# A change to a kernel

A Trainium2 kernel in Tile. Each change is traced through the code before it is run; then its result is given, and at the end why.

## The inputs

From the reference program:

~~~python
D_MODEL = 1024
BATCH = 1
SEQ = 1024
DEPTH = 1
DEC_BATCH = 8
DEC_SEQ = 4
PAST_LEN = 2048
PAGE_SIZE = 128
N_HEADS = 8
N_KV_HEADS = 2
HEAD_DIM = 64
GQA_GROUP = N_HEADS // N_KV_HEADS
ATTN_WIDTH = N_HEADS * HEAD_DIM
KV_WIDTH = N_KV_HEADS * HEAD_DIM
WINDOW = 128
CHUNK = 128
N_GATE_GROUPS = 4
GMLP_WIDTH = D_MODEL - ATTN_WIDTH
GROUP_CH = GMLP_WIDTH // N_GATE_GROUPS
PROJ_WIDTH = ATTN_WIDTH + 2 * KV_WIDTH + 2 * GMLP_WIDTH
D_FF = 2816
RMS_EPS = 1e-6
FFN_RESIDUAL = 0.5
kernel_name = "hymba_gmlp_swa_sink_macaron_step"
_first_inputs = setup_inputs
_narrow_inputs = setup_inputs
~~~

The reference program's inputs, by name, type and shape:

~~~text
x_prompt: float32 [1, 1024, 1024]
x_sample: float32 [8, 4, 1024]
cache_k: float32 [1, 8, 128, 2, 64]
cache_v: float32 [1, 8, 128, 2, 64]
ffn1_norm: float32 [1, 1024]
ffn1_w_gate: float32 [1, 1024, 2816]
ffn1_w_up: float32 [1, 1024, 2816]
ffn1_w_down: float32 [1, 2816, 1024]
mix_norm: float32 [1, 1024]
w_in: float32 [1, 1024, 1792]
attn_sinks: float32 [1, 8]
gmlp_v_norm: float32 [1, 4, 128]
gmlp_w_spatial: float32 [1, 4, 128, 128]
gmlp_b_spatial: float32 [1, 4, 128]
attn_out_norm: float32 [1, 512]
gmlp_out_norm: float32 [1, 512]
w_out: float32 [1, 1024, 1024]
ffn2_norm: float32 [1, 1024]
ffn2_w_gate: float32 [1, 1024, 2816]
ffn2_w_up: float32 [1, 1024, 2816]
ffn2_w_down: float32 [1, 2816, 1024]
final_norm: float32 [1024]
~~~

## The kernel

This version passes the check below. Parts that the changes do not touch are left out, as marked.

~~~python
from collections import deque
from contextlib import ExitStack
import numpy as np
import concourse.bass as bass
import concourse.tile as tile
from concourse import bacc, mybir
from concourse.bass_utils import run_bass_kernel_spmd
from concourse.masks import make_identity
F32 = mybir.dt.float32
F32R = mybir.dt.float32r
BF16 = mybir.dt.bfloat16
I32 = mybir.dt.int32
AF = mybir.ActivationFunctionType
ALU = mybir.AluOpType
AX = mybir.AxisListType
PSUM = bass.MemoryType.PSUM
D = 1024
NF = 22
NP = 11
NT = 1056
H = 528
PC = 264
T = [H, H]
T0 = [0, H]
HPIECES = [[(h, 0, PC), (h, PC, PC)] for h in range(2)]
DOUBLES = [list(range(p, min(p + 2, NP))) for p in range(0, NP, 2)]
NEG = 1.0e30
RATE = [0.5, 0.67, 0.7, 0.5]
ON_POOL = {0: (), 1: (), 2: (2, 5)}
STEPS = [(1, 5, 0, 2), (1, 0, 1, 1), (1, 2, 1, 1)]
LAT = {"rstd": 9.0, "gate": 14.7, "qk": 8.5, "pt": 2.5, "gelu": 7.2, "squares": 7.6, "sample": 12, "burst": 6.5, "keys": 9.6, "norm": 6.5, "factors": 10}
GELU_A = 0.044715 ** 0.5
GELU_C = 0.7978845608028654
def build(nc, tc, ctx, A):
    dbl = ctx.enter_context(tc.tile_pool(name="dbl", bufs=30))
    gp = ctx.enter_context(tc.tile_pool(name="g", bufs=4))
    wp = ctx.enter_context(tc.tile_pool(name="w", bufs=8))
    cp = ctx.enter_context(tc.tile_pool(name="c", bufs=1))
    tp = ctx.enter_context(tc.tile_pool(name="tmp", bufs=9))
    sp = ctx.enter_context(tc.tile_pool(name="small", bufs=4))
    dram = ctx.enter_context(tc.tile_pool(name="dram", bufs=1, space=bass.MemoryType.DRAM))
    psum = ctx.enter_context(ExitStack())
    def psum_pool(banks):
        nonlocal ps
        psum.close()
        ps = psum.enter_context(tc.tile_pool(name=f"ps{banks}", bufs=8 // banks, space=PSUM, reuse_waits="tile"))
    ps = None
    psum_pool(1)
    V, S, G, PE = nc.vector, nc.scalar, nc.gpsimd, nc.tensor
    load = nc.sync.dma_start
    def dtile(nm, shape=(128, 2, H), dt=F32):
        return dbl.tile(list(shape), dt, tag="d", name=nm)
    def gtile(nm, shape=(128, 2, H)):
        return gp.tile(list(shape), F32, tag="g", name=nm)
    def tmp(nm, dt=F32):
        return tp.tile([128, H], dt, tag="tmp", name=nm)
    def pst(nm):
        return ps.tile([128, 512], F32, tag="ps", name=nm)
    def pst2(nm):
        t = ps.tile([128, 2, 512], F32, tag="ps", name=nm)
        return t[:, :, :PC]
    def halves(x):
        return x.rearrange("p (j n) -> p j n", j=2)
    def small(nm, n=4, p=128):
        return sp.tile([p, n], F32, tag=f"s_{nm}", name=nm, bufs=1 if nm[0] == "s" else 2 if nm[0] == "g" else 3)
    class Quad:
        def __init__(self, nm, n, dt=F32, t=None):
            self.t = t or [dtile(f"{nm}{i}", dt=dt) for i in range(n // 2)]
        def __call__(self, k, o, n):
            return self.t[k // 2][:, k % 2, o:o + n]
    ones = cp.tile([128, 128], F32, name="ones")
    V.memset(ones, 1.0)
    ident = cp.tile([128, 128], F32, name="ident")
    make_identity(nc, ident[:])
    gains = cp.tile([128, 44], F32, name="gains")
    rst = cp.tile([128, NT], F32, name="rst")
    def raw_load(src, n=1024):
        raw = wp.tile([128, 1024], F32, tag="raw", name="raw", bufs=6)
        load(raw[:, :n], src)
        return raw
    def wtile(nm, shape=(128, 2, 512)):
        return wp.tile(list(shape), F32R, tag="w", name=nm)
    def wload(src, lo_on=None):
        raw = raw_load(src)
        hi, lo = wtile("whi", (128, 1024)), wtile("wlo", (128, 1024))
        S.copy(hi, raw)
        (lo_on or V).tensor_sub(lo, raw, hi.bitcast(F32))
        return hi, lo
    def wsplit(src):
        w = wtile("wb")
        S.copy(w[:, 0], src)
        V.tensor_sub(w[:, 1], src, w[:, 0].bitcast(F32))
        return w
    def mm3(p, n, w, xh, xl, ks, o, wcol=lambda k: k * 128):
        last = 3 * len(ks) - 1
        for i, k in enumerate(ks):
            for j, (a, b) in enumerate(((0, xh), (0, xl), (1, xh))):
                c = wcol(k)
                PE.matmul(p[:, :n], lhsT=w[a][:, c:c + 128], rhs=b(k, o, n), start=(3 * i + j == 0), stop=(3 * i + j == last))
    def tiny_rsqrt(a, n):
        b, c = small("gr", 5)[:, :n], small("gt", 5)[:, :n]
        V.tensor_scalar(c.bitcast(I32), a.bitcast(I32), 1, None, op0=ALU.arith_shift_right)
        V.tensor_scalar(b.bitcast(I32), c.bitcast(I32), -1, 0x5F3759DF, op0=ALU.mult, op1=ALU.add)
        for i in range(3):
            V.tensor_mul(c, b, b)
            V.scalar_tensor_tensor(c, c, -0.5, a, op0=ALU.mult, op1=ALU.mult)
            V.scalar_tensor_tensor(a if i == 2 else b, c, 1.5, b, op0=ALU.add, op1=ALU.mult)
    def rstd(acc, o, n, mul, eps, put):
        full, rest = n // 128, n % 128
# ... lines 110 to 129 left out
        yield 1.0, 1
    def squares(acc, x, o, n, first, add=None, on=None):
        s = acc[:, o:o + n] if first else tmp("sq")[:, :n]
        if on is None:
            S.activation(s, x, AF.Square)
        else:
            on.tensor_mul(s, x, x)
        if not first:
            (add or G).tensor_add(acc[:, o:o + n], acc[:, o:o + n], s)
    class Prep:
        def __init__(self, X, g0, plan):
            self.X, self.g0, self.plan = X, g0, plan
            self.hi, self.lo, self.acc = [None] * 2, [None] * 2, [None] * 2
            self.units, self.wait, self.gen, self.known = [0, 0], [[], []], [None] * 2, [False] * 2
        def split(self, h, k):
            n = T[h]
            if self.hi[h] is None:
                self.hi[h] = Quad(f"xh{h}", 8, F32R)
                self.lo[h] = Quad(f"xl{h}", 8, F32R)
            x, hi = self.X[h](k, 0, n), self.hi[h](k, 0, n)
            g = gains[:, self.g0 + k:self.g0 + k + 1]
            i = S.activation(hi, x, AF.Copy, scale=g)
            V.scalar_tensor_tensor(self.lo[h](k, 0, n), x, g, hi.bitcast(F32), op0=ALU.mult, op1=ALU.subtract)
            return i
        def square(self, h, k, add=None, on=None):
            first = self.acc[h] is None
            if first:
                self.acc[h] = tmp("acc")
            squares(self.acc[h], self.X[h](k, 0, T[h]), 0, T[h], first, add, on)
        def chunk(self, h, k):
            self.split(h, k)
            self.square(h, k)
        def evac(self, h, fn):
            self.units[h] += 1
            self.wait[h].append(fn)
            for hh in self.plan.get(sum(self.units), ()):
                if self.gen[hh] is None:
                    self.gen[hh] = self.factors(hh)
                next(self.gen[hh])
            for hh in range(2):
                if self.known[hh]:
                    for f in self.wait[hh]:
                        f()
                    self.wait[hh] = []
        def factors(self, h):
            def put(p, o):
                t = T0[h] + o
                S.copy(rst[:, t:t + p.shape[-1]], p)
            g = rstd(self.acc[h], 0, T[h], 1.0 / D, 1e-6, put)
            yield next(g)
            y = next(g)
            self.known[h] = True
            yield y
    def rs(h, o, n):
        return rst[:, T0[h] + o:T0[h] + o + n]
    class Blocks:
        def __init__(self, src, parts=None):
            self.w, self.src = {}, src
            if parts is None:
                self.r1, self.r2 = raw_load(src[:, :1024]), raw_load(src[:, 1024:])
            else:
                self.r1, self.r2 = (wp.tile([128, 1024], F32, tag="raw", name="raw", bufs=6) for _ in range(2))
                self.load(*parts)
        def load(self, *parts):
            for q in parts:
                load((self.r1, self.r2)[q // 2][:, q % 2 * 512:q % 2 * 512 + 512], self.src[:, q * 512:(q + 1) * 512])
        def plain(self, *which):
            for k in which:
                self.w[k] = wsplit({"22": self.r1[:, :512], "11": self.r1[:, 512:], "21": self.r2[:, :512], "12": self.r2[:, 512:]}[k])
            return self.w
        def first_sums(self):
            a11, a21 = self.r1[:, 512:], self.r2[:, :512]
            s13 = wp.tile([128, 1024], F32, tag="raw", name="s13", bufs=6)
            V.tensor_add(s13.rearrange("p (j n) -> p j n", j=2), self.r1.rearrange("p (j n) -> p j n", j=2), a21.unsqueeze(1).to_broadcast([128, 2, 512]))
            V.tensor_add(a21, s13[:, :512], a11)
            return s13, a21
        def sums(self):
            a22, a11, a21, a12 = self.r1[:, :512], self.r1[:, 512:], self.r2[:, :512], self.r2[:, 512:]
            self.w["a"] = wsplit(a11)
            s13, a21 = self.first_sums()
            self.w["s2"] = wsplit(a21)
            self.w["s1"] = wsplit(s13[:, :512])
            self.w["s3"] = wsplit(s13[:, 512:])
            self.w["12"] = wsplit(a12)
            self.w["22"] = wsplit(a22)
            s4 = tmp("s4")[:, :512]
            V.tensor_add(s4, a21, a12)
            self.w["s4"] = wsplit(s4)
            return self
    def operands(X, g0):
        b = {(i, j): [X[j].t[2 * i + kk] for kk in range(2)] for i in range(2) for j in range(2)}
        out = {}
        def norm(i, j):
            for kk in range(2):
                for c in range(2):
                    x, k = b[i, j][kk][:, c], 4 * i + 2 * kk + c
                    V.scalar_tensor_tensor(x, x, gains[:, g0 + k:g0 + k + 1], rs(j, 0, H), op0=ALU.mult, op1=ALU.mult)
        def split(nm, src):
            out[nm] = []
            for kk in range(2):
                hi, lo = dtile("th", dt=F32R), dtile("tl", dt=F32R)
                S.copy(hi, src[kk])
                V.tensor_sub(lo, src[kk], hi.bitcast(F32))
                out[nm].append((hi, lo))
        def each(f):
            for kk in range(2):
                f(kk)
        b11, b12, b21, b22 = b[0, 0], b[0, 1], b[1, 0], b[1, 1]
        norm(0, 0)
        split("a", b11)
        norm(0, 1)
        each(lambda kk: V.tensor_sub(b11[kk], b11[kk], b12[kk]))
        split("s1", b11)
        norm(1, 1)
        each(lambda kk: V.scalar_tensor_tensor(b11[kk], b11[kk], -1.0, b22[kk], op0=ALU.mult, op1=ALU.subtract))
        split("s2", b11)
        each(lambda kk: V.tensor_sub(b12[kk], b22[kk], b12[kk]))
        split("s3", b12)
        norm(1, 0)
        split("12", b21)
        each(lambda kk: V.scalar_tensor_tensor(b21[kk], b11[kk], -1.0, b21[kk], op0=ALU.mult, op1=ALU.subtract))
        split("22", b21)
        split("s4", b22)
        return out
    ORDER = ["a", "s2", "s3", "s1", "s4", "22", "12"]
    SUMS = [2, 4, 6, 7, 8, 10, 12, 14, 15, 16, 18]
    PLAIN = {"22": 0, "a": 512, "12": 1536}
    def ffn(X, P, wgu, wd, residual, first, done, tail):
        ht = {nm: dram.tile([128, NP, H], F32, name=f"ht_{nm}") for nm in ORDER}
        ws = {nm: dram.tile([128, NP, 512], F32, name=f"ws_{nm}") for nm in ("s1", "s2", "s3", "s4")}
        def put_away(p, ga, gb):
            b11, b12, b21, b22 = ga[:, 1], ga[:, 0], gb[:, 1], gb[:, 0]
            m1, m2, t4 = tmp("m1"), tmp("m2"), tmp("t4")
            V.tensor_sub(m1, b11, b12)
            V.tensor_add(m2, b22, m1)
            V.tensor_sub(t4, m2, b21)
            V.tensor_sub(b12, b22, b12)
            for nm, x in (("a", b11), ("s4", b22), ("12", b21), ("s1", m1), ("s2", m2), ("22", t4), ("s3", b12)):
                load(ht[nm][:, p, :], x)
        plan = deque((nm, q) for nm in ORDER for q in DOUBLES)
        loaded, have = deque(), deque()
        rest = deque((h, i) for j in (0, 2) for h in (1, 0) for i in (j, j + 1))
        def fetch(n):
            for nm, q in [plan.popleft() for _ in range(min(n, len(plan)))]:
                n, p0 = len(q), q[0]
                raw, t = wp.tile([128, 1024], F32, tag="raw", name="raw", bufs=6), dtile("ht")
                src = ws[nm][:, p0:p0 + n, :] if nm in ws else wd[p0:p0 + n, :, PLAIN[nm]:PLAIN[nm] + 512].rearrange("p k n -> k p n")
                tc.keep_in_program_order(load(t[:, :n], ht[nm][:, p0:p0 + n, :]))
                tc.keep_in_program_order(load(raw[:, :n * 512].rearrange("p (a n) -> p a n", a=n), src))
                loaded.append((n, raw, t))
        def split(n):
            for n, raw, t in [loaded.popleft() for _ in range(min(n, len(loaded)))]:
                th, tl = dtile("hh", dt=F32R), dtile("hl", dt=F32R)
                wh, wl = wtile("whi", (128, 1024)), wtile("wlo", (128, 1024))
                S.copy(wh[:, :n * 512], raw[:, :n * 512])
                V.tensor_sub(wl[:, :n * 512], raw[:, :n * 512], wh[:, :n * 512].bitcast(F32))
                S.copy(th[:, :n], t[:, :n])
                V.tensor_sub(tl[:, :n], t[:, :n], th[:, :n].bitcast(F32))
                have.append([((wh, th, i), (wh, tl, i), (wl, th, i)) for i in range(n)])
        def reload():
            if rest:
                h, i = rest.popleft()
                if type(X[h]) is Quad:
                    X[h] = [None] * 4
                X[h][i] = dtile(f"x{h}{i}")
                tc.keep_in_program_order(load(X[h][i], residual(i, h)))
        def sum_down(p):
            b = Blocks(wd[p])
            s13, s2 = b.first_sums()
            s4 = b.r1[:, :512]
            V.tensor_add(s4, s2, b.r2[:, 512:])
            for nm, x in (("s1", s13[:, :512]), ("s3", s13[:, 512:]), ("s2", s2), ("s4", s4)):
                load(ws[nm][:, p, :], x)
        ga, gb = gtile("ga"), gtile("gb")
        raws = [dtile(f"raw_up{i}") for i in range(2)]
        def products(w, h):
            tiles = [(row, j, pst("pg")) for row in range(2) for j in range(2)]
            for k in range(8):
                for row, j, p in tiles:
                    wk, c = w[f"{row + 1}{k // 4 + 1}"], k % 4 * 128
                    for i, (a, b) in enumerate(((0, P.hi), (0, P.lo), (1, P.hi))):
                        PE.matmul(p[:, :PC], lhsT=wk[:, a, c:c + 128], rhs=b[h](k, j * PC, PC), start=(k == 0 and i == 0), stop=(k == 7 and i == 2))
            return [((ga, gb)[row][:, h, j * PC:(j + 1) * PC], raws[row][:, h, j * PC:(j + 1) * PC], j * PC, p[:, :PC]) for row, j, p in tiles]
        def gate(w, h):
            for a, _, o, p in products(w, h):
                src = p
                if not P.known[h]:
                    S.copy(a, p)
                    src = a
                def evac(o=o, a=a, src=src):
                    r = rs(h, o, PC)
                    V.tensor_mul(a, src, r)
                    S.activation(a, a, AF.Silu)
                    V.tensor_mul(a, a, r)
                P.evac(h, evac)
        def up(w, h):
            for a, raw, o, p in products(w, h):
                src = p
                if not P.known[h]:
                    src = raw
                    S.copy(src, p)
                P.evac(h, lambda a=a, src=src: V.tensor_mul(a, src, a))
        for h in range(2):
            gate(first[0], h)
            up(first[1], h)
        pair0 = ga, gb
        psum_pool(2)
        B = operands(X, P.g0)
        units = [(p, m) for p in range(1, NP) for m in range(2)]
        W, st = {}, {}
        def prepare(n):
            if n < len(units):
                W[n] = Blocks(wgu[units[n]]).sums().w
        def mm(ps_, n, nm, start):
            w, b = W[n][nm], B[nm]
            for j in range(2):
                for kk in range(4):
                    for i, (a, c) in enumerate(((0, 0), (0, 1), (1, 0))):
                        PE.matmul(ps_[:, j], lhsT=w[:, a, kk * 128:(kk + 1) * 128], rhs=b[kk // 2][c][:, kk % 2, j * PC:(j + 1) * PC],
                                  start=(start and kk == 0 and i == 0), stop=(kk == 3 and i == 2), skip_group_check=True)
        def keep(nm, p):
            t = tmp(nm)
            S.copy(halves(t), p)
            return t
        def begin(n):
            if n < len(units):
                st[n] = pst2("pa")
                mm(st[n], n, "a", True)
        G_ = {}
        prepare(0)
        begin(0)
        for n, (p, m) in enumerate(units):
            a = st.pop(n)
            s = keep("s", a)
            if m == 0:
                G_[p] = gtile("ga"), gtile("gb")
            ga, gb = G_[p]
            def out(dst, c, t, neg):
                if m == 0:
                    V.tensor_add(halves(dst), c, halves(t))
                    return
                x = tmp("x")
                V.tensor_add(halves(x), c, halves(t))
                if neg:
                    V.scalar_tensor_tensor(dst, x, -1.0, dst, op0=ALU.mult, op1=ALU.mult)
                else:
                    V.tensor_mul(dst, x, dst)
            mm(a, n, "s2", False)
            u = keep("u", a)
            c = pst2("pc")
            mm(c, n, "s1", True)
            mm(a, n, "s3", False)
            v = keep("v", a)
            prepare(n + 1)
            if n == len(units) - 1:
                fetch(2)
            if n == 1:
                put_away(0, *pair0)
            if n in SUMS:
                sum_down(SUMS.index(n))
            out(gb[:, 1], c, v, True)
            b = pst2("pb")
            mm(b, n, "12", True)
            out(ga[:, 0], b, s, False)
            begin(n + 1)
            if n == len(units) - 1:
                split(2)
            mm(a, n, "22", False)
            if m == 0:
                S.activation(halves(gb[:, 0]), a, AF.Silu, scale=-1.0)
                S.activation(gb[:, 1], gb[:, 1], AF.Silu, scale=-1.0)
            else:
                V.scalar_tensor_tensor(halves(gb[:, 0]), a, -1.0, halves(gb[:, 0]), op0=ALU.mult, op1=ALU.mult)
            mm(c, n, "s4", False)
            out(ga[:, 1], c, u, False)
            if m == 0:
                S.activation(ga, ga, AF.Silu)
            else:
                if n == len(units) - 1:
                    fetch(2)
                put_away(p, *G_.pop(p))
            W.pop(n)
        U = [dtile(f"u{i}") for i in range(2)]
        def evacuate(nm, d, p, j0, nj):
            def x(row, h):
                c = 4 * row + d
                return (X[h].t if type(X[h]) is Quad else X[h])[c // 2][:, c % 2, j0 * PC:(j0 + nj) * PC].rearrange("p (j n) -> p j n", j=nj)
            def add(row, col, src, by):
                V.scalar_tensor_tensor(x(row, 2 - col), src, by, x(row, 2 - col), op0=ALU.mult, op1=ALU.add)
                if (nm, row, col) in (("s1", 1, 2), ("s4", 0, 2), ("22", 1, 1), ("12", 0, 1)):
                    done(2 - col, j0, nj, 4 * row + d)
            p = p[:, :nj]
            u = halves(U[d // 2][:, d % 2])
            if nm == "a":
                S.copy(u, p)
                add(0, 1, p, 0.5)
            elif nm == "s2":
                V.tensor_sub(u, u, p)
                add(0, 2, u, 0.5)
            elif nm == "s3":
                V.tensor_add(u, u, p)
                add(1, 1, u, -0.5)
                add(1, 2, u, -0.5)
            elif nm == "s1":
                add(1, 2, p, -0.5)
                add(0, 2, p, 0.5)
            else:
                add(*{"s4": (0, 2, p, 0.5), "22": (1, 1, p, -0.5), "12": (0, 1, p, 0.5)}[nm])
        for nm in ORDER:
            late = tail and nm == ORDER[-1]
            if nm == "s1":
                X[:] = [Quad(f"x{h}", 8, t=X[h]) for h in range(2)]
            sizes = [1, 1, 4] if late else [1, 1, 1, 1, 2]
            for bi, size in enumerate(sizes):
                while (plan or loaded) and len(have) < size + 2 and len(have) < 4:
                    split(1)
                    fetch(1)
                    reload()
                ops = [o for _ in range(size) for o in have.popleft()]
                if bi == 0:
                    ps_ = [None] * 4
                end = bi == len(sizes) - 1
                if late and end:
                    tail()
                for j0, nj in ((0, 1), (1, 1)) if late and end else ((0, 2),):
                    for d in range(4):
                        if ps_[d] is None:
                            ps_[d] = pst2("pd")
                        for j in range(j0, j0 + nj):
                            for oi, o in enumerate(ops):
                                for i, (w, t, k) in enumerate(o):
                                    PE.matmul(ps_[d][:, j], lhsT=w[:, k * 512 + d * 128:k * 512 + (d + 1) * 128], rhs=t[:, k, j * PC:(j + 1) * PC],
                                              start=(bi == 0 and oi == 0 and i == 0), stop=(end and oi == len(ops) - 1 and i == 2))
                        if end:
                            evacuate(nm, d, ps_[d][:, j0:j0 + nj], j0, nj)
    def plain_weights(wgu):
        return [Blocks(wgu[0, i]).plain("11", "21", "12", "22") for i in range(2)]
    def pair(x, i, t, n):
        return x[2 * i:2 * i + 2, :, t:t + n].rearrange("k p n -> p k n")
    X = [Quad(f"x{h}", 8) for h in range(2)]
    P1 = Prep(X, 0, {8: [0], 10: [0], 12: [1], 14: [1]})
    def load_x(h, *ks):
        for k in ks:
            load(X[h](k, 0, H), A["x"][k, :, T0[h]:T0[h] + H])
    load(gains, A["gains"])
    load_x(0, 0)
    gb_ = Blocks(A["f1_gu"][0, 0], (1, 2))
    pw = pst("warm")
    for _ in range(10):
        PE.matmul(pw[:, :128], lhsT=ones, rhs=ones, start=True, stop=True)
    load_x(0, 1, 2, 3)
    gb_.load(0, 3)
    gb_.plain("11", "21")
    for k in range(4):
        P1.split(0, k)
    load_x(0, 4, 5, 6, 7)
    first = [gb_.plain("12", "22")]
    for k in range(4, 8):
        P1.split(0, k)
    first.append(Blocks(A["f1_gu"][0, 1]).plain("11", "21", "12", "22"))
    load_x(1, *range(8))
    for k in range(8):
        P1.square(0, k, V)
    for k in range(8):
        P1.split(1, k)
    for k in range(8):
        P1.square(1, k, V)
    def mixer_consts():
        dist = tmp("dist")[:, :256]
        load(dist, A["dist"])
        for h in range(8):
# ... lines 501 to 511 left out
    class Interleave:
        def __init__(self):
            self.pending, self.active, self.now, self.credit, self.width = deque(), [], 0.0, 0.0, 2
        def later(self, gen, wait=None):
            if wait is not None:
                self.active.append((self.now + wait, False, gen))
            else:
                self.pending.append(gen)
        def step(self, must=False):
            started = sum(a[1] for a in self.active)
            if self.pending and started < self.width:
                self.active.append((self.now, True, self.pending.popleft()))
            ready = [a for a in self.active if a[0] <= self.now] or (must and sorted(self.active, key=lambda a: a[0])[:1])
            if not ready:
                return False
            a = ready[0]
            self.active.remove(a)
            got = next(a[2], None)
            if got:
                self.now += got[0]
                self.credit -= got[0]
                self.active.append((self.now + got[1], a[1], a[2]))
            return True
        def __call__(self, cost, rate):
            self.now += cost
            self.credit = min(self.credit + rate * cost, LAT["burst"])
            while self.credit > 0 and self.step():
                pass
        def until(self, done):
            while not done() and (self.pending or self.active):
                self.step(must=True)
    I = Interleave()
    finished, have_v = {}, set()
    def count(h, which, of):
        finished[h, which] = finished.get((h, which), 0) + 1
        if finished[h, which] == of:
            finished[h, which] = True
            I.later(norm_out(h, which), wait=LAT["norm"])
    QT, UT, GNS = [None] * 2, [None] * 2, [None] * 2
    def gelu2(y, p, r, n):
        s = tmp("gs")
        V.tensor_mul(y, p, r)
        S.activation(s[:, :n], y, AF.Square, scale=GELU_A)
        V.scalar_tensor_tensor(s[:, :n], s[:, :n], 1.0, y, op0=ALU.add, op1=ALU.mult)
        S.activation(s[:, :n], s[:, :n], AF.Tanh, scale=GELU_C)
        V.scalar_tensor_tensor(y, s[:, :n], 1.0, y, op0=ALU.add, op1=ALU.mult)
    def proj(P, h, kind, i, w, rate):
# ... lines 559 to 563 left out
        for hh, o, n in HPIECES[h]:
            p = pst("pp")
            mm3(p, n, w, P.hi[h], P.lo[h], range(8), o)
            def evac(o=o, n=n, pp=p[:, :n]):
                r = rs(h, o, n)
                if kind == "k":
                    V.tensor_mul(KT[:, T0[h] + o:T0[h] + o + n], pp, r)
                elif kind == "v":
                    V.tensor_mul(y[:, o:o + n], pp, r)
                elif kind == "q":
                    V.scalar_tensor_tensor(QT[h](i, o, n), pp, 0.125, r, op0=ALU.mult, op1=ALU.mult)
                elif kind == "u":
                    gelu2(UT[h](i, o, n), pp, r, n)
                else:
                    gelu2(y[:, o:o + n], pp, r, n)
# ... lines 579 to 586 left out
    def new_keys(h):
        p = pst("pt")
        t = tmp("kt")
        if h == 1:
            PE.transpose(p[:, 0:128], KT[:, H + 384:H + 512], ident)
            S.copy(t[:, :128], p[:, :128])
            load(A["pk"], t[:, :128])
        PE.transpose(p[:16, 128:256], KT[:, T0[h] + 512:T0[h] + 528], ident)
        S.copy(t[:16, 128:256], p[:16, 128:256])
        load(A["skn"][16 * h:16 * h + 16], t[:16, 128:256])
        yield 0.2, 0
    def token_major(y):
        p, p2 = pst("pt"), pst("pt2")
        for j in range(4):
            PE.transpose(p[:, j * 128:(j + 1) * 128], y[:, j * 128:(j + 1) * 128], ident)
        PE.transpose(p2[:16, :128], y[:, 512:528], ident)
        return p, p2
    def values(h, y):
        p, p2 = token_major(y)
        S.copy(VT[:, 4 * h:4 * h + 4, :], p.rearrange("p (j c) -> p j c", j=4))
        S.copy(VS[:, h, :], p2[:16, :128])
        if h == 1:
            load(A["pv"], VT[:, 7, :])
        load(A["svn"][16 * h:16 * h + 16], VS[:, h, :])
        have_v.add(h)
        yield 0.5, 0
# ... lines 613 to 623 left out
        for i, (src, j, m, _) in enumerate(rows):
# ... lines 625 to 627 left out
        for i, (src, j, m, dst) in enumerate(rows):
# ... lines 629 to 639 left out
    def gate_mix(h, g, gn, np_, nj, bias, w, o):
        pm = pst("pm")
        for j in range(nj):
            PE.matmul(pm[:, j * np_:(j + 1) * np_], lhsT=gn[:, j, :], rhs=w[:, g, :], start=True, stop=True)
        n = nj * np_
        m = tmp("mix")
        mv = m[:, :n].rearrange("p (j i) -> p j i", j=nj)
        V.scalar_tensor_tensor(mv, pm[:, :n].rearrange("p (j i) -> p j i", j=nj), gains[:, 40 + g:41 + g], bias[:, g:g + 1, :].to_broadcast([128, nj, np_]), op0=ALU.mult, op1=ALU.add)
        u = UT[h](g, o, n)
        V.scalar_tensor_tensor(u, m[:, :n], 0.5, u, op0=ALU.mult, op1=ALU.mult)
    def attention(b, c):
# ... lines 651 to 658 left out
        Pt = gtile("P", (128, 4, 256))
        mx, nm, sm = small("mx"), small("nm"), small("den")
# ... lines 661 to 682 left out
        PT = gtile("PT", (128, 2, 512))
# ... lines 684 to 716 left out
        V.tensor_reduce(mc, Sx, axis=AX.X, op=ALU.max)
        V.tensor_scalar(mc, mc, sinks_s, -1.0, op0=ALU.max, op1=ALU.mult)
        S.activation(Sx, Sx, AF.Exp, bias=mc, accum_out=sm)
        S.activation(es, mc, AF.Exp, bias=sinks_s)
# ... lines 721 to 746 left out
    orst, held = [[None, None], [None, None]], []
    def raw_out(h, which):
        return (QT[h], 16) if which == 0 else (UT[h], 20)
    def norm_out(h, which):
        src, _ = raw_out(h, which)
        n = T[h]
        acc, r = tmp("oacc"), tmp("orst")
        orst[h][which] = r
        for k in range(4):
            squares(acc, src(k, 0, n), 0, n, k == 0)
        yield 0.0, LAT["squares"]
        yield from rstd(acc, 0, n, 1.0 / 512, 1e-6, lambda p, o: S.copy(r[:, o:o + p.shape[-1]], p))
        done.add((h, which))
    def split_out(h, which):
        I.until(lambda: finished.get((h, which)) is True)
        src, g0 = raw_out(h, which)
        n = T[h]
        hi, lo = Quad(f"ah{which}", 4, F32R), Quad(f"al{which}", 4, F32R)
        parts[h][which] = hi, lo
        for k in range(4):
            x, g = src(k, 0, n), gains[:, g0 + k:g0 + k + 1]
            S.activation(hi(k, 0, n), x, AF.Copy, scale=g)
            V.scalar_tensor_tensor(lo(k, 0, n), x, g, hi(k, 0, n).bitcast(F32), op0=ALU.mult, op1=ALU.subtract)
    def out_proj(h, which, i, w, prep, rate):
        hi, lo = parts[h][which]
        for d in (2 * i, 2 * i + 1):
            for hh, o, n in HPIECES[h]:
                p = pst("pw")
                mm3(p, n, w, hi, lo, range(4), o, lambda k: (4 * (d % 2) + k) * 128)
                def evac(d=d, o=o, n=n, p=p):
                    t = tmp("wo")
                    V.tensor_mul(t[:, :n], p[:, :n], orst[h][which][:, o:o + n])
                    x = X[h](d, o, n)
                    G.tensor_add(x, x, t[:, :n])
                    if which == 0 and (h, o, n) == HPIECES[h][-1]:
                        prep(h, d)
                held.append(evac)
                I(n * 12 / 2400, rate)
                if len(held) > 4:
                    I.until(lambda: (h, which) in done)
                if (h, which) in done:
                    while held:
                        held.pop(0)()
    Pm, P2 = Prep(X, 8, {2: [0], 4: [0], 8: [1], 12: [1]}), Prep(X, 24, {8: [1], 11: [1]})
    def to_mixer(h, j0, nj, d):
        if h == 0:
            Pm.chunk(h, d)
        else:
            Pm.split(h, d)
    ffn(X, P1, A["f1_gu"], A["f1_d"], lambda i, h: pair(A["x"], i, T0[h], H), first, to_mixer, None)
    alibi = wp.tile([128, 8, 256], BF16, tag="w", name="alibi")
    psum_pool(1)
    sinks = cp.tile([128, 8], F32, name="sinks")
    gate_c = wp.tile([128, 2, 4, 128], F32, tag="w", name="gate_c")
    bsp, wt = gate_c[:, 0], gate_c[:, 1]
    bss = cp.tile([128, 4, 16], F32, name="bss")
    wts = cp.tile([16, 4, 16], F32, name="wts")
    sinks_s = cp.tile([128, 1], F32, name="sinks_s")
    KT = dtile("KT", (128, NT))
    VT = dtile("VT", (128, 8, 128))
    VS = cp.tile([16, 2, 128], F32, name="VS")
    kinds = [("k", 0), ("v", 0)] + [(t, i) for t in "qug" for i in range(4)]
    jobs = [("p", h, kind, i) for h in range(2) for kind, i in kinds] + [("o", h, which, i) for h in range(2) for which in (1, 0) for i in range(4)]
    spill = dram.tile([8, 128, NT], F32, name="spill")
    def final(h, d):
        P2.split(h, d)
        P2.square(h, d, V if h else G)
        load(spill[d, :, T0[h]:T0[h] + H], X[h](d, 0, H))
    def weight(t, h, kind, i):
        return wload(A["w_in"][{"k": 0, "v": 1, "q": 2, "u": 6, "g": 10}[kind] + i] if t == "p" else A["w_out"][kind, i], lo_on=G if t == "p" and i else None)
    w = weight(*jobs[0])
    wnext = weight(*jobs[1])
    for k in range(8):
        Pm.square(1, k)
    for job, ahead in zip(jobs, jobs[1:] + [None]):
        if job != jobs[0]:
# ... lines 823 to 826 left out
        I.width = 1 if t == "p" and h == 0 else 2
# ... lines 828 to 840 left out
        if (t, h, kind, i) == ("o", 0, 0, 3):
            I.later(P2.factors(0), wait=LAT["factors"])
        w = wnext
    I.until(lambda: P2.known[0])
    first = plain_weights(A["f2_gu"])
# ... lines 846 to 848 left out
    def last(h, j0, nj, d):
        if (h, d, j0, nj) in STEPS:
            next(ends[0])
        for piece, (hh, j, m) in enumerate(pieces):
            if hh == h and j0 <= j < j0 + nj:
                one(piece, h, j * PC, m * PC, d)
    def tail():
        next(ends[0])
        ends.pop()
    def one(piece, h, o, n, d):
        first = piece not in fin
# ... lines 860 to 864 left out
        def put(p, o2):
            m = p.shape[-1]
            r = tmp("fr")
            S.copy(r[:, :m], p)
            for k in range(8):
                x, g = X[h](k, o + o2, m), gains[:, 32 + k:33 + k]
                if k in ON_POOL[piece]:
                    S.activation(x, x, AF.Copy, scale=g)
                    G.tensor_mul(x, x, r[:, :m])
                else:
                    V.scalar_tensor_tensor(x, x, g, p if piece == 2 else r[:, :m], op0=ALU.mult, op1=ALU.mult)
                if k % 2:
                    load(pair(A["y"], k // 2, T0[h] + o + o2, m), X[h].t[k // 2][:, :, o + o2:o + o2 + m])
# ... lines 878 to 881 left out
    for _ in ends[0]:
        pass
def _heads():
    return np.concatenate([np.arange(64) + 64 * (4 * c + g) for g in range(4) for c in range(2)])
def _ktile(w):
    n = w.shape[1] // 128
    return w.reshape(8, 128, n, 128).transpose(2, 1, 0, 3).reshape(n, 128, 1024)
def _blocks(w):
    b = w.reshape(2, 4, 128, 2, NP, 128).transpose(4, 3, 0, 2, 1, 5).reshape(NP, 2, 2, 128, 512)
    return np.concatenate([b[:, 1, 1], b[:, 0, 0], b[:, 1, 0], b[:, 0, 1]], axis=2)
def _down(w):
    b = w.reshape(2, NP, 128, 2, 512).transpose(1, 3, 0, 2, 4)
    return np.concatenate([b[:, 1, 1], b[:, 0, 0], b[:, 1, 0], b[:, 0, 1]], axis=2)
def _tokens():
    return np.concatenate([np.arange(512), 1024 + np.arange(16), 512 + np.arange(512), 1040 + np.arange(16)])
def _cols(*vs):
    return np.concatenate([v.reshape(-1, 128).T for v in vs], axis=1)
def layout(i):
# ... lines 900 to 913 left out
    a["sinks"] = np.tile(i["attn_sinks"][0][None], (128, 1))
    a["sinks_s"] = np.tile(np.repeat(i["attn_sinks"][0], 4), 4)[:, None]
    a["vn"] = np.tile(i["gmlp_v_norm"][0][None], (16, 1, 1))
    a["bsp"] = np.tile(i["gmlp_b_spatial"][0][None], (128, 1, 1))
    a["bss"] = np.tile(i["gmlp_b_spatial"][0][None, :, :4], (128, 1, 4))
    wt = i["gmlp_w_spatial"][0].transpose(2, 0, 1)
    a["wt"] = wt
    a["wts"] = np.tile(wt[:4, :, :4], (4, 1, 4))
# ... lines 922 to 928 left out
    row = np.arange(128)
# ... lines 930 to 936 left out
OUTS = {"y": (8, 128, NT), "pk": (128, 128), "pv": (128, 128), "skc": (8, 124, 128), "svc": (8, 124, 128),
        "skn": (32, 128), "svn": (32, 128), "scv": (32, 4, 128)}
def program(shapes):
    nc = bacc.Bacc("TRN2", target_bir_lowering=False, num_devices=1, dynamic_dma_scratch_size=1024)
    aps = {k: nc.dram_tensor(k, s, F32, kind="ExternalInput").ap() for k, s in shapes.items()}
    aps.update({k: nc.dram_tensor(k, s, F32, kind="ExternalOutput").ap() for k, s in OUTS.items()})
    with tile.TileContext(nc) as tc, ExitStack() as ctx:
        build(nc, tc, ctx, aps)
    return nc
def kernel(**inputs):
    arrays = layout(inputs)
    nc = program({k: v.shape for k, v in arrays.items()})
    r = run_bass_kernel_spmd(nc, [arrays], core_ids=[0]).results[0]
    y = np.empty((NT, D), np.float32)
    y[_tokens()] = r["y"].reshape(D, NT).T
    kv = [np.concatenate([r[f"s{c}c"], r[f"s{c}n"].reshape(8, 4, 128)], axis=1).reshape(1, 8, 128, 2, 64) for c in "kv"]
    return (y[:1024].reshape(1, 1024, D), y[1024:].reshape(8, 4, D),
            r["pk"].reshape(1, 1, 128, 2, 64), r["pv"].reshape(1, 1, 128, 2, 64),
            kv[0], kv[1], r["scv"].reshape(1, 8, 4, 512))
~~~

## The check

Each version is built for the chip and then run in the instruction-level simulator with its race detector on. The run must end, and the outputs must be finite and agree with the reference within bounds. A version can fail by a data race, a semaphore race, a deadlock, NaN or inf, wrong values, a read of memory that it has not written, or a refusal by the build. The simulator fills memory that was never written with NaN and refuses most reads of bytes that still belong to an earlier tile. Tile gives a tile its slot at its first write; tiles of one tag take their slots in the order in which the code first writes them, while other ready work may be reordered; a deadlock over slots is found when the kernel is built.

## Change 1, to the kernel above

~~~diff
--- before.py
+++ after.py
@@ -26,8 +26,8 @@
 DOUBLES = [list(range(p, min(p + 2, NP))) for p in range(0, NP, 2)]
 NEG = 1.0e30
 RATE = [0.5, 0.67, 0.7, 0.5]
-ON_POOL = {0: (), 1: (), 2: (2, 5)}
-STEPS = [(1, 5, 0, 2), (1, 0, 1, 1), (1, 2, 1, 1)]
+ON_POOL = {0: (), 1: (), 2: (1, 4, 6)}
+STEPS = [(1, 5, 0, 2), (1, 0, 1, 1), (1, 1, 1, 1)]
 LAT = {"rstd": 9.0, "gate": 14.7, "qk": 8.5, "pt": 2.5, "gelu": 7.2, "squares": 7.6, "sample": 12, "burst": 6.5, "keys": 9.6, "norm": 6.5, "factors": 10}
 GELU_A = 0.044715 ** 0.5
 GELU_C = 0.7978845608028654
@@ -163,14 +163,16 @@
             self.units[h] += 1
             self.wait[h].append(fn)
             for hh in self.plan.get(sum(self.units), ()):
-                if self.gen[hh] is None:
-                    self.gen[hh] = self.factors(hh)
-                next(self.gen[hh])
+                self.step(hh)
             for hh in range(2):
                 if self.known[hh]:
                     for f in self.wait[hh]:
                         f()
                     self.wait[hh] = []
+        def step(self, h):
+            if self.gen[h] is None:
+                self.gen[h] = self.factors(h)
+            next(self.gen[h])
         def factors(self, h):
             def put(p, o):
                 t = T0[h] + o
@@ -184,7 +186,7 @@
         return rst[:, T0[h] + o:T0[h] + o + n]
     class Blocks:
         def __init__(self, src, parts=None):
-            self.w, self.src = {}, src
+            self.w, self.src, self.s13 = {}, src, None
             if parts is None:
                 self.r1, self.r2 = raw_load(src[:, :1024]), raw_load(src[:, 1024:])
             else:
@@ -203,19 +205,20 @@
             V.tensor_add(s13.rearrange("p (j n) -> p j n", j=2), self.r1.rearrange("p (j n) -> p j n", j=2), a21.unsqueeze(1).to_broadcast([128, 2, 512]))
             V.tensor_add(a21, s13[:, :512], a11)
             return s13, a21
-        def sums(self):
-            a22, a11, a21, a12 = self.r1[:, :512], self.r1[:, 512:], self.r2[:, :512], self.r2[:, 512:]
-            self.w["a"] = wsplit(a11)
-            s13, a21 = self.first_sums()
-            self.w["s2"] = wsplit(a21)
-            self.w["s1"] = wsplit(s13[:, :512])
-            self.w["s3"] = wsplit(s13[:, 512:])
-            self.w["12"] = wsplit(a12)
-            self.w["22"] = wsplit(a22)
-            s4 = tmp("s4")[:, :512]
-            V.tensor_add(s4, a21, a12)
-            self.w["s4"] = wsplit(s4)
-            return self
+        def __getitem__(self, nm):
+            if nm not in self.w:
+                if nm in ("s1", "s2", "s3") and self.s13 is None:
+                    self.s13, self.s2 = self.first_sums()
+                if nm == "s4":
+                    src = tmp("s4")[:, :512]
+                    V.tensor_add(src, self.s2, self.r2[:, 512:])
+                elif nm[0] == "s":
+                    src = {"s1": self.s13, "s2": self.s2, "s3": self.s13}[nm]
+                    src = src if nm == "s2" else src[:, :512] if nm == "s1" else src[:, 512:]
+                else:
+                    src = {"22": self.r1[:, :512], "a": self.r1[:, 512:], "12": self.r2[:, 512:]}[nm]
+                self.w[nm] = wsplit(src)
+            return self.w[nm]
     def operands(X, g0):
         b = {(i, j): [X[j].t[2 * i + kk] for kk in range(2)] for i in range(2) for j in range(2)}
         out = {}
@@ -235,24 +238,25 @@
             for kk in range(2):
                 f(kk)
         b11, b12, b21, b22 = b[0, 0], b[0, 1], b[1, 0], b[1, 1]
-        norm(0, 0)
-        split("a", b11)
-        norm(0, 1)
-        each(lambda kk: V.tensor_sub(b11[kk], b11[kk], b12[kk]))
-        split("s1", b11)
-        norm(1, 1)
-        each(lambda kk: V.scalar_tensor_tensor(b11[kk], b11[kk], -1.0, b22[kk], op0=ALU.mult, op1=ALU.subtract))
-        split("s2", b11)
-        each(lambda kk: V.tensor_sub(b12[kk], b22[kk], b12[kk]))
-        split("s3", b12)
-        norm(1, 0)
-        split("12", b21)
-        each(lambda kk: V.scalar_tensor_tensor(b21[kk], b11[kk], -1.0, b21[kk], op0=ALU.mult, op1=ALU.subtract))
-        split("22", b21)
-        split("s4", b22)
-        return out
+        def build(nm):
+            if nm == "a":
+                norm(0, 0)
+            elif nm == "s1":
+                norm(0, 1)
+                each(lambda kk: V.tensor_sub(b11[kk], b11[kk], b12[kk]))
+            elif nm == "s2":
+                norm(1, 1)
+                each(lambda kk: V.scalar_tensor_tensor(b11[kk], b11[kk], -1.0, b22[kk], op0=ALU.mult, op1=ALU.subtract))
+            elif nm == "s3":
+                each(lambda kk: V.tensor_sub(b12[kk], b22[kk], b12[kk]))
+            elif nm == "12":
+                norm(1, 0)
+            elif nm == "22":
+                each(lambda kk: V.scalar_tensor_tensor(b21[kk], b11[kk], -1.0, b21[kk], op0=ALU.mult, op1=ALU.subtract))
+            split(nm, {"a": b11, "s1": b11, "s2": b11, "s3": b12, "s4": b22, "12": b21, "22": b21}[nm])
+        return out, build
     ORDER = ["a", "s2", "s3", "s1", "s4", "22", "12"]
-    SUMS = [2, 4, 6, 7, 8, 10, 12, 14, 15, 16, 18]
+    SUMS = [3, 4, 6, 7, 8, 10, 12, 14, 15, 16, 18]
     PLAIN = {"22": 0, "a": 512, "12": 1536}
     def ffn(X, P, wgu, wd, residual, first, done, tail):
         ht = {nm: dram.tile([128, NP, H], F32, name=f"ht_{nm}") for nm in ORDER}
@@ -280,7 +284,10 @@
         def split(n):
             for n, raw, t in [loaded.popleft() for _ in range(min(n, len(loaded)))]:
                 th, tl = dtile("hh", dt=F32R), dtile("hl", dt=F32R)
-                wh, wl = wtile("whi", (128, 1024)), wtile("wlo", (128, 1024))
+                if tail and not plan and len(loaded) < 2:
+                    wh, wl = (gp.tile([128, 1024], F32R, tag="g", name=x) for x in ("whg", "wlg"))
+                else:
+                    wh, wl = wtile("whi", (128, 1024)), wtile("wlo", (128, 1024))
                 S.copy(wh[:, :n * 512], raw[:, :n * 512])
                 V.tensor_sub(wl[:, :n * 512], raw[:, :n * 512], wh[:, :n * 512].bitcast(F32))
                 S.copy(th[:, :n], t[:, :n])
@@ -302,44 +309,37 @@
                 load(ws[nm][:, p, :], x)
         ga, gb = gtile("ga"), gtile("gb")
         raws = [dtile(f"raw_up{i}") for i in range(2)]
-        def products(w, h):
+        def products(stage, w, h):
             tiles = [(row, j, pst("pg")) for row in range(2) for j in range(2)]
             for k in range(8):
+                if (stage, k) in P.plan:
+                    P.step(P.plan[stage, k])
                 for row, j, p in tiles:
                     wk, c = w[f"{row + 1}{k // 4 + 1}"], k % 4 * 128
                     for i, (a, b) in enumerate(((0, P.hi), (0, P.lo), (1, P.hi))):
                         PE.matmul(p[:, :PC], lhsT=wk[:, a, c:c + 128], rhs=b[h](k, j * PC, PC), start=(k == 0 and i == 0), stop=(k == 7 and i == 2))
-            return [((ga, gb)[row][:, h, j * PC:(j + 1) * PC], raws[row][:, h, j * PC:(j + 1) * PC], j * PC, p[:, :PC]) for row, j, p in tiles]
-        def gate(w, h):
-            for a, _, o, p in products(w, h):
-                src = p
-                if not P.known[h]:
-                    S.copy(a, p)
-                    src = a
-                def evac(o=o, a=a, src=src):
-                    r = rs(h, o, PC)
-                    V.tensor_mul(a, src, r)
-                    S.activation(a, a, AF.Silu)
-                    V.tensor_mul(a, a, r)
-                P.evac(h, evac)
-        def up(w, h):
-            for a, raw, o, p in products(w, h):
-                src = p
-                if not P.known[h]:
-                    src = raw
-                    S.copy(src, p)
-                P.evac(h, lambda a=a, src=src: V.tensor_mul(a, src, a))
+            for row, j, p in tiles:
+                S.copy(((ga, gb) if stage % 2 == 0 else raws)[row][:, h, j * PC:(j + 1) * PC], p[:, :PC])
         for h in range(2):
-            gate(first[0], h)
-            up(first[1], h)
-        pair0 = ga, gb
+            for i in range(2):
+                products(2 * h + i, first[i], h)
         psum_pool(2)
-        B = operands(X, P.g0)
+        def finish_pair0():
+            r = rst.rearrange("p (h n) -> p h n", h=2)
+            for g, u in zip((ga, gb), raws):
+                V.tensor_mul(g, g, r)
+                S.activation(g, g, AF.Silu)
+                V.tensor_mul(g, g, r)
+                V.tensor_mul(g, g, u)
+            return ga, gb
+        B, build = operands(X, P.g0)
         units = [(p, m) for p in range(1, NP) for m in range(2)]
         W, st = {}, {}
         def prepare(n):
             if n < len(units):
-                W[n] = Blocks(wgu[units[n]]).sums().w
+                W[n] = Blocks(wgu[units[n]])
+                for nm in ("a", "s2", "s1", "s3", "12", "22", "s4"):
+                    W[n][nm]
         def mm(ps_, n, nm, start):
             w, b = W[n][nm], B[nm]
             for j in range(2):
@@ -355,10 +355,57 @@
             if n < len(units):
                 st[n] = pst2("pa")
                 mm(st[n], n, "a", True)
-        G_ = {}
-        prepare(0)
-        begin(0)
-        for n, (p, m) in enumerate(units):
+        G_ = {1: (gtile("ga"), gtile("gb"))}
+        def first_two():
+            ga, gb = G_[1]
+            for n in range(2):
+                W[n] = Blocks(wgu[units[n]])
+            a, c, b, t = [None] * 2, [None] * 2, [None] * 2, {}
+            def both(nm, ps_, start):
+                build(nm)
+                for n in range(2):
+                    if start:
+                        ps_[n] = pst2("pa")
+                    mm(ps_[n], n, nm, start)
+            def save(nm, dst):
+                S.copy(halves(dst), a[0])
+                t[nm] = keep(nm, a[1])
+            def result(ps_, dst, nm, neg=False):
+                V.tensor_add(halves(dst), ps_[0], halves(dst))
+                S.activation(dst, dst, AF.Silu, scale=-1.0 if neg else 1.0)
+                x = tmp("x")
+                V.tensor_add(halves(x), ps_[1], halves(t[nm]))
+                if neg:
+                    V.scalar_tensor_tensor(dst, x, -1.0, dst, op0=ALU.mult, op1=ALU.mult)
+                else:
+                    V.tensor_mul(dst, x, dst)
+            both("a", a, True)
+            save("s", ga[:, 0])
+            build("s1")
+            both("s2", a, False)
+            save("u", ga[:, 1])
+            for n in range(2):
+                c[n] = pst2("pc")
+                mm(c[n], n, "s1", True)
+            both("s3", a, False)
+            save("v", gb[:, 1])
+            result(c, gb[:, 1], "v", True)
+            both("s4", c, False)
+            result(c, ga[:, 1], "u")
+            pair0 = finish_pair0()
+            prepare(2)
+            both("12", b, True)
+            result(b, ga[:, 0], "s")
+            build("22")
+            begin(2)
+            for n in range(2):
+                mm(a[n], n, "22", False)
+            S.activation(halves(gb[:, 0]), a[0], AF.Silu, scale=-1.0)
+            V.scalar_tensor_tensor(halves(gb[:, 0]), a[1], -1.0, halves(gb[:, 0]), op0=ALU.mult, op1=ALU.mult)
+            put_away(0, *pair0)
+            put_away(1, *G_.pop(1))
+        first_two()
+        for n, (p, m) in list(enumerate(units))[2:]:
             a = st.pop(n)
             s = keep("s", a)
             if m == 0:
@@ -383,8 +430,6 @@
             prepare(n + 1)
             if n == len(units) - 1:
                 fetch(2)
-            if n == 1:
-                put_away(0, *pair0)
             if n in SUMS:
                 sum_down(SUMS.index(n))
             out(gb[:, 1], c, v, True)
@@ -407,6 +452,8 @@
             else:
                 if n == len(units) - 1:
                     fetch(2)
+                    reload()
+                    reload()
                 put_away(p, *G_.pop(p))
             W.pop(n)
         U = [dtile(f"u{i}") for i in range(2)]
@@ -439,9 +486,9 @@
             late = tail and nm == ORDER[-1]
             if nm == "s1":
                 X[:] = [Quad(f"x{h}", 8, t=X[h]) for h in range(2)]
-            sizes = [1, 1, 4] if late else [1, 1, 1, 1, 2]
+            sizes = [6] if late else [1, 1, 1, 1, 2]
             for bi, size in enumerate(sizes):
-                while (plan or loaded) and len(have) < size + 2 and len(have) < 4:
+                while (plan or loaded) and len(have) < max(size, min(size + 2, 4)):
                     split(1)
                     fetch(1)
                     reload()
@@ -467,7 +514,7 @@
     def pair(x, i, t, n):
         return x[2 * i:2 * i + 2, :, t:t + n].rearrange("k p n -> p k n")
     X = [Quad(f"x{h}", 8) for h in range(2)]
-    P1 = Prep(X, 0, {8: [0], 10: [0], 12: [1], 14: [1]})
+    P1 = Prep(X, 0, {(1, 2): 0, (2, 0): 0, (2, 4): 1, (3, 0): 1})
     def load_x(h, *ks):
         for k in ks:
             load(X[h](k, 0, H), A["x"][k, :, T0[h]:T0[h] + H])
@@ -787,7 +834,7 @@
                 if (h, which) in done:
                     while held:
                         held.pop(0)()
-    Pm, P2 = Prep(X, 8, {2: [0], 4: [0], 8: [1], 12: [1]}), Prep(X, 24, {8: [1], 11: [1]})
+    Pm, P2 = Prep(X, 8, {2: [0], 4: [0], 8: [1], 12: [1]}), Prep(X, 24, {(1, 7): 1, (2, 3): 1})
     def to_mixer(h, j0, nj, d):
         if h == 0:
             Pm.chunk(h, d)
~~~

### Trace

1. The hunks, in order:
- `ON_POOL`, `STEPS`: piece 2 sends k = 1, 4, 6 through ScalarE and GpSimd; the third step of `ends[0]` moves to d = 1.
- `Prep.step`: factored out of `evac`; touches `rst`.
- `Blocks`: `sums` becomes a lazy `__getitem__`; tags `raw` (6 slots), `w` (8), `tmp`.
- `operands`: returns `build(nm)`; tag `d` (30).
- `SUMS`: first entry 2 becomes 3.
- `split`: the last weight pairs go to tag `g` (4 slots).
- `products`, `finish_pair0`, `prepare`: PSUM is copied raw into `ga`, `gb`, `raws`; the scaling comes later.
- `first_two`: units 0 and 1 interleaved; tag `ps` (4 slots of 2 banks), `w`, `raw`, `g`, `d`.
- The main loop starts at n = 2; two extra `reload()` calls at n = 19.
- `sizes` is `[6]` when late; new `while` bound.
- The `P1` and `P2` plans are keyed by (stage, k).

2. Is `rst` written before its moved reads? `factors` yields twice. `P1` steps half 0 at (1,2) and (2,0), and half 1 at (2,4) and (3,0): two steps each. `P2` steps half 1 at (1,7) and (2,3), and half 0 is finished by `I.until(lambda: P2.known[0])`. The readers `norm` and `finish_pair0` are traced after all four `products` calls. The view `rst.rearrange("p (h n) -> p h n", h=2)` is [128,2,528], which is the shape of `ga`. The body of `rstd` is left out, so its PSUM use is not counted.

3. Are the lazy weights the same values? `first_sums` overwrites only `a21` (`r2[:, :512]`). "a" reads `r1[:, 512:]`, "22" reads `r1[:, :512]`, "12" reads `r2[:, 512:]`, none of which is overwritten. In `first_two` the first sum requested is "s2", which sets `self.s13, self.s2` before "s4" reads `self.s2`. The sources equal those of the removed `sums`.

4. Are the operands built in a valid order? The order is a, s1, s2, s3, s4, 12, 22. "s4" splits `b22`, normalised by `norm(1, 1)` under "s2" and not written afterwards. "22" uses `b11` as "s2" left it and `b21` after `norm(1, 0)`. `result` forms `ps_[0] + dst`, applies Silu with scale −1 for "v", then multiplies by `ps_[1] + t[nm]`, negated for "v". These are the m = 0 and m = 1 branches of `out`, with the main loop's Silu between them.

5. Do the PSUM slots suffice? `a[0]`, `a[1]`, `c[0]`, `c[1]` fill the 4 slots. `result(c, ga[:, 1], "u")` is the last read of both `c`, and frees two slots for `b[0]`, `b[1]`. `result(b, ga[:, 0], "s")` frees those before `begin(2)` writes `st[2]`. The peak is 4 of 4. VectorE reads each with one PSUM input, and ScalarE reads are legal.

6. Tags `g` and `d`. Tag `g` holds `ga`, `gb` and the two tiles of `G_[1]`: 4 of 4, released by the two `put_away` calls before `G_[2]` is written. Tag `d` at `build("s4")` holds 20 split tiles, `b11`, `b21`, `b22` (6) and `raws` (2): 28. At "12" it holds 24 + 4 = 28. At "22", `b11` is released by the `scalar_tensor_tensor`, leaving 28 + 2 = 30 of 30.

7. Tag `w` around `prepare(2)`. First writes come in this order: a0, a1, s2(0), s2(1), s1(0), s1(1), s3(0), s3(1), s4(0), s4(1), each released after its `mm`. Then come the seven of unit 2 (a, s2, s1, s3, 12, 22, s4), and only then 12(0), 12(1), 22(0), 22(1), because `both("12", b, True)` follows `prepare(2)`. Seven held tiles leave one slot, through which 12(0) and 12(1) can pass one after the other. The count of `w` alone closes; the order matters for the next step.

8. Tag `raw`, `bufs=6`, run by hand.
- `W[n] = Blocks(wgu[units[n]])` for n = 0, 1 loads r1(0), r2(0), r1(1), r2(1): 4 slots.
- `both("s2", a, False)` writes `s13` for each unit: 6 slots.
- `both("s3", a, False)` makes the last read of each `s13`: back to 4.
- r2(0) and r2(1) still have a read to come, `wsplit(self.r2[:, 512:])` for "12". r1(0) and r1(1) still have `wsplit(self.r1[:, :512])` for "22".
- `prepare(2)` loads r1(2), r2(2): 6 slots. "a" is split from r1(2).
- `W[2]["s2"]` calls `first_sums`, whose `V.tensor_add(s13.rearrange(...), ...)` writes a seventh `raw` tile.

9. Can any of the six be released first?
- r2(0), r2(1): their last reads are `S.copy(w[:, 0], src)` and the `tensor_sub` into 12(0), 12(1), which are later in tag `w` than s2(2).
- r1(0), r1(1): their last reads write 22(0), 22(1), later still.
- r1(2), r2(2): both are inputs of the blocked `tensor_add` itself.

The first write of s2(2) is `S.copy(w[:, 0], src)` with `src` = `a21`, which waits for `V.tensor_add(a21, s13[:, :512], a11)`, which reads the `s13` that has no slot. Tiles of one tag are first written in code order, so 12(0) cannot be written ahead of s2(2). The cycle is: `s13`(2) needs a `raw` slot, the slot needs 12(0), 12(0) follows s2(2), and s2(2) needs `s13`(2). In the removed `sums`, all seven splits of a block were traced together, so a block's three `raw` tiles could be released before later blocks needed slots. Here four tiles outlive the start of the next block, and 4 + 3 = 7 exceeds 6.

10. `SUMS` still has 11 entries, all in 2..19, so every `ws[nm][:, p, :]` for p = 0..10 is written; the last is at n = 18, before `fetch(2)` at n = 19.

11. The late `split`. `plan` has 7 × 6 = 42 entries, and `fetch` runs two ahead, so `len(loaded)` is 1 after each single pop. `plan` is empty for splits 40 and 41 only. Splits 36 to 39 take 8 `w` slots and splits 40, 41 take 4 `g` slots, giving the 6 entries that `sizes = [6]` pops. A [128,1024] F32R tile is 4096 bytes against a 4224-byte slot.

12. The extra `reload()` calls take `X[1][0]` and `X[1][1]` after `operands` has used the old tiles; all 8 entries of `rest` are loaded before "s1". `(1, 1, 1, 1)` is met by `done(1, 1, 1, 1)` from ("12", 0, 1). In the `ON_POOL` branch GpSimd reads `x` and `r`, both in SBUF. The rest of `one` is left out.

13. Weighing. Values, PSUM, `g` and `d` close on the printed lines, the last three at their exact limits. The slot cycle of steps 8 and 9 arises at `prepare(2)` in the first `ffn` call, does not depend on timing, and is found when the kernel is built, before any data check runs. The forecast is a deadlock over the `raw` slots.

Verdict before the run: it deadlocks (chance of passing: 6 in 100).

### Result

The version deadlocked.

~~~text
DeadlockException: Deadlock detected!
Tile gss_9200 (needed by I-9202, InstMemset from kernel.py::670) is waiting for a slot of tag 's_gss' of pool 'small' (bufs=2); all of that tag's slots are held by gss_8964, gss_9057.
Tile gv_9731 (needed by I-9732, InstMemset from kernel.py::117) is waiting for a slot of tag 's_gv' of pool 'small' (bufs=2); all of that tag's slots are held by gv_8064, gv_8298.
Tile s13_1136 (needed by I-1137, InstTensorTensor from kernel.py::205) is waiting for a slot of tag 'raw' of pool 'w' (bufs=6); all of that tag's slots are held by raw_1129, raw_1131, raw_752, raw_754, raw_756, raw_758.
If the tiles on a line above must be live at the same time, raise bufs= for their tag or give some of them another tag.
  line 995, in kernel: nc = program({k: v.shape for k, v in arrays.items()})
  line 990, in program: with tile.TileContext(nc) as tc, ExitStack() as ctx:
~~~

## Trying a fix

Steps 8 and 9 found it. `s13_1136`, needed by I-1137, is the seventh `raw` tile: `raw_752` to `raw_758` are the pairs of units 0 and 1, `raw_1129` and `raw_1131` those of unit 2. The `s_gss` and `s_gv` lines are likely later work stopped behind it.

~~~diff
--- before.py
+++ after.py
@@ -338,5 +338,6 @@
         def prepare(n):
             if n < len(units):
-                W[n] = Blocks(wgu[units[n]])
+                if n not in W:
+                    W[n] = Blocks(wgu[units[n]])
                 for nm in ("a", "s2", "s1", "s3", "12", "22", "s4"):
                     W[n][nm]
@@ -394,5 +395,5 @@
             result(c, ga[:, 1], "u")
             pair0 = finish_pair0()
-            prepare(2)
+            W[2] = Blocks(wgu[units[2]])
             both("12", b, True)
             result(b, ga[:, 0], "s")
@@ -401,4 +402,5 @@
             for n in range(2):
                 mm(a[n], n, "22", False)
+            prepare(2)
             S.activation(halves(gb[:, 0]), a[0], AF.Silu, scale=-1.0)
             V.scalar_tensor_tensor(halves(gb[:, 0]), a[1], -1.0, halves(gb[:, 0]), op0=ALU.mult, op1=ALU.mult)
~~~

Unit 2 now only loads its two `raw` tiles early, 6 of 6, and `begin(2)` splits "a" alone. The full `prepare(2)` follows the last reads of the four older tiles, so `s13` finds a slot: 3 of 6. Tag `w` then holds at most 7 of 8 for unit 2, and the main loop starts as before. The risks are `d`, `g` and `ps` at their exact limits, and a fault in the left-out `rstd` or the late tail. Chance of passing: 82 in 100.

The patched version passed the check.

The run confirms that the slot cycle is gone and that the tags at their limits still build; the patched version was not run on a chip. The patch cures the fault: unit 2's `s13` is requested after units 0 and 1 have read their tiles for the last time. Given up is the place of unit 2's other six splits ahead of "12" and "22"; its "a" split now also comes after "12", though still ahead of "22". A seventh `raw` slot would meet the count 4 + 3 = 7; its space is uncounted and it was not run.

## Why change 1 failed

The deciding rule comes from the check's description of Tile: a tile gets its slot at its first write, and tiles of one tag are first written in code order. So a slot whose last read writes a later tile of tag `w` cannot be freed past an earlier one that waits.

The original has the same `first_sums` line, but `sums` split all seven weights before the next block was loaded.

On a chip. The build stops while the instructions are being ordered, so no program exists and nothing reaches a chip.

The trace in hindsight. Steps 8 and 9 decided it, and the message bears them out.

One false detail stands in step 11: "`len(loaded)` is 1 after each single pop". After the pop for split 41 it is 0; that split still goes to tag `g`.

The patch leaves the tiles of tags `ps`, `g` and `d` in steps 5 and 6 as they were, and the patched version passes in the simulator, so those counts fit. Steps 2 and 12 rested partly on left-out lines of `rstd` and `one`, and said so. No second fault showed.

To carry over. When eager preparation becomes lazy or two units are interleaved, find the new last read of each source tile and count its tag's live tiles at the next prefetch. If the count exceeds `bufs`, check whether every releasing read waits for the blocked tile, be it through its data or because it writes a tile that comes later in its own tag than one waiting on the blocked slot.
